# A change to a kernel

A Trainium2 kernel in Tile. Each change is traced through the code before it is run; then its result is given, and at the end why.

## The inputs

From the reference program:

~~~python
D_MODEL = 1024
BATCH = 1
SEQ = 1024
DEPTH = 1
PLE_DIM = 256
A_WIDTH = D_MODEL // 4
A_DK = 64
A_DV = 64
A_HEADS = A_WIDTH // A_DV
A_CHUNK = 16
B_WIDTH = D_MODEL // 4
B_CH = 64
B_GROUPS = B_WIDTH // B_CH
B_CHUNK = 128
C_WIDTH = D_MODEL // 2
C_NOPE = 64
C_ROPE = 32
C_V = 64
C_HEADS = C_WIDTH // C_V
C_Q_RANK = 384
C_KV_RANK = 256
Q_BLOCK = 128
ROPE_THETA = 10000.0
MIX_WIDTH = A_WIDTH + B_WIDTH + C_WIDTH
IN_SIZES = (A_WIDTH, A_WIDTH, A_WIDTH, A_WIDTH, B_WIDTH, B_WIDTH, C_Q_RANK, C_KV_RANK, C_ROPE)
IN_COLS = sum(IN_SIZES)
IN_SPLITS = tuple(int(s) for s in np.cumsum(IN_SIZES)[:-1])
D_FF = int(math.ceil(8 * D_MODEL / 3 / 256)) * 256
LN_EPS = 1e-5
RMS_EPS = 1e-6
DEEPNORM_ALPHA = (2 * DEPTH) ** 0.25
DEEPNORM_BETA = (8 * DEPTH) ** -0.25
kernel_name = "hybrid_hgrn2_sgu_mla_deepnorm"
_first_inputs = setup_inputs
_narrow_inputs = setup_inputs
~~~

The reference program's inputs, by name, type and shape:

~~~text
x: float32 [1, 1024, 1024]
p: float32 [1, 1, 1024, 256]
positions: int32 [1, 1024]
ln_in_g: float32 [1024]
ln_in_b: float32 [1024]
w_in: float32 [1, 1024, 2208]
hgrn_lb_logits: float32 [1, 256]
hgrn_norm_g: float32 [1, 256]
sgu_ln_g: float32 [1, 256]
sgu_ln_b: float32 [1, 256]
sgu_w_s: float32 [1, 4, 128, 128]
sgu_b_s: float32 [1, 4, 128]
mla_q_norm_g: float32 [1, 384]
mla_w_uq: float32 [1, 384, 768]
mla_kv_norm_g: float32 [1, 256]
mla_w_ukv: float32 [1, 256, 1024]
w_out: float32 [1, 1024, 1024]
ln1_g: float32 [1, 1024]
ln1_b: float32 [1, 1024]
w_gate_up: float32 [1, 1024, 5632]
w_down: float32 [1, 2816, 1024]
ple_w_gate: float32 [1, 1024, 1024]
ple_w_proj: float32 [1, 256, 1024]
ln2_g: float32 [1, 1024]
ln2_b: float32 [1, 1024]
~~~

## The kernel

This version passes the check below. Parts that the changes do not touch are left out, as marked.

~~~python
import math
from contextlib import ExitStack
import numpy as np
import concourse.bass as bass
import concourse.tile as tile
from concourse import mybir
F32 = mybir.dt.float32
F32R = mybir.dt.float32r
BF16 = mybir.dt.bfloat16
I32 = mybir.dt.int32
AF = mybir.ActivationFunctionType
ALU = mybir.AluOpType
AX = mybir.AxisListType
P = 128
S = 1024
D = 1024
NT = S // P
NK = D // P
FF = 2816
NF = FF // P
LN_EPS = 1e-5
RMS_EPS = 1e-6
ALPHA = 2.0 ** 0.25
QSCALE = 96.0 ** -0.5
NEG = -1e30
LEVELS = (1, 2, 4, 8, 16, 32, 64)
INV2PI = 1.0 / (2.0 * math.pi)
PIECES = []
# ... lines 29 to 36 left out
def build(tc, A, out):
    nc = tc.nc
    ctx = ExitStack()
    with ctx:
        cp = ctx.enter_context(tc.tile_pool(name="cp", bufs=1))
        wpool = ctx.enter_context(tc.tile_pool(name="wpool", bufs=1))
        xp = ctx.enter_context(tc.tile_pool(name="xp", bufs=1, reuse_waits="tile"))
        front = ExitStack()
        mp = front.enter_context(tc.tile_pool(name="mp", bufs=1, reuse_waits="tile"))
        pp = front.enter_context(tc.tile_pool(name="pp", bufs=1, space=bass.MemoryType.PSUM, reuse_waits="tile"))
        dp = ctx.enter_context(tc.tile_pool(name="dp", bufs=1, space=bass.MemoryType.DRAM))
        uid = [0]
        def nm(s):
            uid[0] += 1
            return f"{s}_{uid[0]}"
        def pg(shape=(P, 1024), dt=F32, n="pg"):
            return mp.tile(list(shape), dt, tag="pg", name=nm(n), bufs=8)
        def big(shape, dt=F32, n="big"):
            return mp.tile(list(shape), dt, tag="big", name=nm(n), bufs=4)
        def hslot(shape, dt=F32R, n="hs"):
            return mp.tile(list(shape), dt, tag="hs", name=nm(n), bufs=4)
        def smt(tag, bufs):
            def f(shape, dt=F32, n=tag):
                return mp.tile(list(shape), dt, tag=tag, name=nm(n), bufs=bufs)
            return f
# ... lines 62 to 64 left out
        def ld(shape, dt=F32, n="ld"):
            return xp.tile(list(shape), dt, tag="X", name=nm(n), bufs=2)
        def sm(shape, dt=F32, n="sm"):
            return xp.tile(list(shape), dt, tag="XM", name=nm(n), bufs=2)
        def ti(tag, w=8, bufs=4):
            return cp.tile([P, w], F32, tag="ti" + tag, name=nm("ti" + tag), bufs=bufs)
        def psu(n="u"):
            return pp.tile([P, 1024], F32, tag="u", name=nm(n), bufs=2)
        def psb(n="b"):
            return pp.tile([P, 512], F32, tag="b", name=nm(n), bufs=2)
        def psc(n="c"):
            return pp.tile([P, 512], F32, tag="c", name=nm(n), bufs=1)
        def psd(n="d"):
            return pp.tile([P, 512], F32, tag="d", name=nm(n), bufs=1)
        def dram(shape, n):
            return dp.tile(list(shape), F32, name=nm(n))
        mm = nc.tensor.matmul
        act = nc.scalar.activation
        V = nc.vector
        G = nc.gpsimd
        dma = nc.sync.dma_start
        sdma = nc.scalar.dma_start
        def sub_lo(eng, lo, src, hi):
            eng.tensor_tensor(out=lo, in0=src, in1=hi, op=ALU.subtract)
        npage = [0]
        def wpage(src, w=1024, gain=None, spot=None):
            raw = wpool.tile([P, 1024], F32, tag="raw", name=nm("raw"), bufs=3)
            dma(out=raw[:, :w], in_=src)
            pool, tag, bufs = spot or (wpool, "W", 10)
            hi = pool.tile([P, 1024], F32R, tag=tag, name=nm("whi"), bufs=bufs)
            lo = pool.tile([P, 1024], F32R, tag=tag, name=nm("wlo"), bufs=bufs)
            npage[0] += 1
            if gain is None:
                nc.scalar.copy(out=hi[:, :w], in_=raw[:, :w])
                sub_lo(G if npage[0] % 4 == 0 else V, lo[:, :w], raw[:, :w], hi[:, :w])
            else:
                act(out=hi[:, :w], in_=raw[:, :w], func=AF.Copy, scale=gain)
                V.scalar_tensor_tensor(out=lo[:, :w], in0=raw[:, :w], scalar=gain, in1=hi[:, :w],
                                       op0=ALU.mult, op1=ALU.subtract)
            return hi, lo
        def const(name, shape, dt=F32):
            t = cp.tile(list(shape), dt, name=nm(name))
            dma(out=t, in_=A[name])
            return t
        mhalf = cp.tile([P, 8], F32, name="mhalf")
        G.memset(mhalf, -0.5)
        def rstd_of(r, var, eps, mul=1.0):
            G.tensor_scalar(out=r, in0=var, scalar1=mul, scalar2=eps, op0=ALU.mult, op1=ALU.add)
            G.tensor_tensor(out=r, in0=r, in1=mhalf[:, :r.shape[1]], op=ALU.pow)
        def ln_stats(src, width, tag):
            k = width // min(width, 512)
            w = width // k
            st = cp.tile([P, k, 6], F32, tag="bn" + tag, name=nm("bnst"), bufs=1)
            for i in range(k):
                V.bn_stats(out=st[:, i, :], in_=src[:, i * w:(i + 1) * w])
            t = ti(tag)
            V.bn_aggr(out=t[:, 0:2], in_=st)
            rstd_of(t[:, 2:3], t[:, 1:2], LN_EPS)
            return t
        def ln_apply(dst, src, t, g, b, eng=None):
            if eng is not None:
                V.scalar_tensor_tensor(out=t[:, 3:4], in0=t[:, 0:1], scalar=-1.0, in1=t[:, 2:3],
                                       op0=ALU.mult, op1=ALU.mult)
                act(out=dst, in_=src, func=AF.Identity, scale=t[:, 2:3], bias=t[:, 3:4])
                V.tensor_tensor(out=dst, in0=dst, in1=g, op=ALU.mult)
                eng.tensor_tensor(out=dst, in0=dst, in1=b, op=ALU.add)
                return
            V.scalar_tensor_tensor(out=dst, in0=src, scalar=t[:, 0:1], in1=g, op0=ALU.subtract, op1=ALU.mult)
            V.scalar_tensor_tensor(out=dst, in0=dst, scalar=t[:, 2:3], in1=b, op0=ALU.mult, op1=ALU.add)
        def to_hT(src, t, hThi, hTlo):
            ps = psu("hT")
            for k in range(NK):
                nc.tensor.transpose(out=ps[:, k * P:(k + 1) * P], in_=src[:, k * P:(k + 1) * P], identity=ident)
            v = ps.rearrange("p (k n) -> p k n", k=NK)
            c = (t % 4) * P
            dh = hThi[t // 4][:, :, c:c + P]
            nc.scalar.copy(out=dh, in_=v)
            V.tensor_tensor(out=hTlo[t // 4][:, :, c:c + P], in0=v, in1=dh, op=ALU.subtract)
        def new_hT():
            hi = [hslot([P, NK, 512], n="hThi") for _ in range(2)]
            lo = [hslot([P, NK, 512], n="hTlo") for _ in range(2)]
            return hi, lo
# ... lines 147 to 158 left out
        def ple_pair(k):
            hl = big([P, 2, S], F32R, n="pT")
            for pairs, name, hi, lo, eng in ((pT, "pT", hl[:, 0, :], hl[:, 1, :], V),
                                             (wp, "w_pp", pg(dt=F32R, n="wph"), pg(dt=F32R, n="wpl"), G)):
                raw = wpool.tile([P, 1024], F32, tag="raw", name=nm("raw"), bufs=3)
                dma(out=raw, in_=A[name][k])
                nc.scalar.copy(out=hi, in_=raw)
                sub_lo(eng, lo, raw, hi)
                pairs.append((hi, lo))
        def x_load(t):
            xt = pg(n="x")
            dma(out=xt, in_=A["x"][t])
            return xt
# ... lines 172 to 180 left out
        def ple(t, hf):
            ps = (psc, psd)[hf]("ple")
            c = slice(hf * 512, hf * 512 + 512)
            tc_ = slice(t * P, (t + 1) * P)
            for k in range(2):
                mm(ps, pT[k][0][:, tc_], wp[k][0][:, c], start=(k == 0), stop=False)
                mm(ps, pT[k][0][:, tc_], wp[k][1][:, c], start=False, stop=False)
                mm(ps, pT[k][1][:, tc_], wp[k][0][:, c], start=False, stop=(k == 1))
            o = smH([P, 512], n="plo")
            nc.scalar.copy(out=o, in_=ps)
            dma(out=pl_d[t][:, c], in_=o)
        def w_in_T(i):
            return wpage(A["w_inT"][i])
        def nat_mm(ps, t, pages, width):
            n = 0
            for (hi, lo, ks) in pages:
                for j, k in enumerate(ks):
                    th = hThi[t // 4][:, k, (t % 4) * P:(t % 4 + 1) * P]
                    tl = hTlo[t // 4][:, k, (t % 4) * P:(t % 4 + 1) * P]
                    wh = hi[:, j * width:(j + 1) * width]
                    wl = lo[:, j * width:(j + 1) * width]
                    mm(ps, th, wh, start=(k == 0), stop=False)
                    mm(ps, th, wl, start=False, stop=False)
                    mm(ps, tl, wh, start=False, stop=(k == NK - 1))
        def nat_pages(name, width, per):
            pages = []
            k = 0
            i = 0
            while k < NK:
                ks = list(range(k, min(k + per, NK)))
                hi, lo = wpage(A[name][i][:, :len(ks) * width], len(ks) * width)
                pages.append((hi, lo, ks))
                k += per
                i += 1
            return pages
        def x_tile(t):
            xt = xts[t] if t < len(xts) else x_load(t)
            mv = ln_stats(xt, D, "l")
            ln_apply(xt, xt, mv, lnin[:, 0, :], lnin[:, 1, :], V)
            dma(out=h_d[t], in_=xt)
            to_hT(xt, t, hThi, hTlo)
        ai_pages = nat_pages("w_ai", 512, 2)
        norm_g = cp.tile([P, 256], F32, name="norm_g")
        dma(out=norm_g, in_=A["rows256"][0:1, 2, :].partition_broadcast(P))
        for t in range(NT):
# ... lines 226 to 231 left out
            nc.scalar.copy(out=vg[:, :256], in_=ps[:, :256])
            act(out=vg[:, 256:], in_=ps[:, 256:], func=AF.Silu)
            G.tensor_tensor(out=vg[:, 256:], in0=vg[:, 256:], in1=norm_g, op=ALU.mult)
            dma(out=v_d[t // 2][:, t % 2, :], in_=vg[:, :256])
# ... lines 236 to 238 left out
        cmask = cp.tile([P, P], BF16, name="cmask")
        V.tensor_copy(out=cmask, in_=cmaskf)
        identb = cp.tile([P, P], BF16, name="identb")
        V.tensor_copy(out=identb, in_=ident)
        lbt = cp.tile([P, 8], F32, name="lbt")
        dma(out=lbt[:, 0:2], in_=A["lbl"])
        V.tensor_tensor(out=lbt[:, 2:4], in0=lbt[:, 0:2], in1=lbt[:, 0:2], op=ALU.subtract)
        act(out=lbt[:, 2:4], in_=lbt[:, 2:4], func=AF.Exp)
        V.reciprocal(out=lbt[:, 4:6], in_=lbt[:, 2:4])
        V.tensor_tensor(out=lbt[:, 4:6], in0=lbt[:, 4:6], in1=lbt[:, 2:4], op=ALU.mult)
# ... lines 249 to 251 left out
        invf = cp.tile([P, 16], F32, name="invf")
        dma(out=invf, in_=A["invf"][0:1, :].partition_broadcast(P))
        posf = cp.tile([P, NT], F32, name="posf")
        V.tensor_copy(out=posf, in_=pos_i)
        NP_ = len(PIECES)
# ... lines 257 to 266 left out
        U = big([P, 2 * NP_, P], n="U")
# ... lines 268 to 286 left out
        t4 = t3[:, :, None, :].to_broadcast([P, NT, 4, 16])
        act(out=C4[:, :, :, 0:16], in_=c4, func=AF.Sin)
        act(out=C4[:, :, :, 16:32], in_=c4, func=AF.Sin)
        act(out=S4[:, :, :, 0:16], in_=t4, func=AF.Sin)
        act(out=S4[:, :, :, 16:32], in_=t4, func=AF.Sin, scale=-1.0)
        CS = []
        for nmx, src in (("C", C4), ("S", S4)):
            ps = psu("CS")
            for t in range(NT):
                nc.tensor.transpose(out=ps[:, t * P:(t + 1) * P],
# ... lines 297 to 300 left out
        CT, ST = CS
        def T_mm(pss, page):
            hi, lo = page
            for k in range(NK):
                wh = hi[:, k * P:(k + 1) * P]
                wl = lo[:, k * P:(k + 1) * P]
                for hf in range(2):
                    mm(pss[hf], wh, hThi[hf][:, k, :], start=(k == 0), stop=False)
                    mm(pss[hf], wh, hTlo[hf][:, k, :], start=False, stop=False)
                for hf in range(2):
                    mm(pss[hf], wl, hThi[hf][:, k, :], start=False, stop=(k == NK - 1))
        Fg, Kg, Qg = [], [], []
        for g in range(2):
            f = pg(n="f")
            kk = pg(n="k")
            pu = psu("af")
            pss = [pu[:, 0:512], pu[:, 512:1024]]
            T_mm(pss, w_in_T(g))
            for hf in range(2):
                c = slice(hf * 512, hf * 512 + 512)
                act(out=f[:, c], in_=pss[hf], func=AF.Sigmoid)
            V.tensor_scalar(out=f, in0=f, scalar1=lbt[:, 2 + g:3 + g], scalar2=lbt[:, 6 + g:7 + g],
                            op0=ALU.mult, op1=ALU.add)
# ... lines 324 to 326 left out
        for g in range(2):
            q = big([P, 2, S], n="q")
            G.memset(q[0:64, 1, :], 0.0)
            G.memset(q[64:128, 0, :], 0.0)
            pu = psu("aq")
            pss = [pu[:, 0:512], pu[:, 512:1024]]
            T_mm(pss, w_in_T(2 + g))
            for hf in range(2):
                c = slice(hf * 512, hf * 512 + 512)
                for hh in range(2):
                    r = slice(hh * 64, hh * 64 + 64)
                    act(out=q[r, hh, c], in_=pss[hf][r, :], func=AF.Silu)
            Qg.append(q)
        mski = sm([P, 64 * len(LEVELS)], I32, n="mski")
        dma(out=mski, in_=A["lmask"])
        masks = cp.tile([P, 64 * len(LEVELS)], mybir.dt.uint8, name="masks")
        V.tensor_copy(out=masks, in_=mski)
        Sc = [big([P, 4, 4, P], n="S") for _ in range(2)]
        for tp in range(4):
            ps = psu("dg")
            for tt in range(2):
                t = tp * 2 + tt
# ... lines 349 to 355 left out
        HF = S // 2
# ... lines 357 to 361 left out
        T = [[Fg[g][:, hf * HF:(hf + 1) * HF] for hf in range(2)] for g in range(2)]
        Tl = [pg(n="Tl") for _ in range(2)]
        Toff = 0
        for li, l in enumerate(LEVELS):
            nb = 64 // l
            n = HF // (2 * l)
            for hf in range(2):
                ps = psu("lv")
                for tt in range(4):
                    t = hf * 4 + tt
# ... lines 372 to 393 left out
        def put_mix(src, t, nt, k0, psf, smf):
            w = nt * 256
            ps = psf("mx")
            for j in range(2 * nt):
                nc.tensor.transpose(out=ps[:, j * P:(j + 1) * P], in_=src[:, j * P:(j + 1) * P], identity=ident)
            m = smf([P, 512], n="m")
            nc.scalar.copy(out=m[:, :w], in_=ps[:, :w])
            for j in range(nt):
                dma(out=mix_d[t // 4][t % 4 + j, :, k0:k0 + 2, :],
                    in_=m[:, j * 256:(j + 1) * 256].rearrange("p (k n) -> p k n", k=2))
        kvs = pg([P, NT, 2, 64], n="kvs")
        for tp in range(4):
            vv = ld([P, 2, 256], n="vk")
            dma(out=vv, in_=v_d[tp])
            pk = psc("kE")
            for tt in range(2):
                t = 2 * tp + tt
# ... lines 411 to 414 left out
            nc.scalar.copy(out=kE, in_=pk)
            pv = psc("kv")
            for tt in range(2):
                for g in range(2):
# ... lines 419 to 430 left out
        for t in range(NT):
            ps = psb("cq")
            nat_mm(ps[:, :384], t, q_pages, 384)
            cn = sm([P, 384], n="cn")
            ss = ti("c")
            act(out=cn, in_=ps[:, :384], func=AF.Square, accum_out=ss[:, 0:1])
            r = ss[:, 1:2]
            rstd_of(r, ss[:, 0:1], RMS_EPS, 1.0 / 384)
            act(out=cn, in_=ps[:, :384], func=AF.Copy, scale=r)
            dma(out=cn_d[t][:, 0:384], in_=cn)
        sgp = pg(n="sgp")
# ... lines 442 to 452 left out
        def hgrn_out(tp):
# ... lines 454 to 456 left out
            dma(out=gg, in_=g_d[tp])
            po = psc("ho")
            for tt in range(2):
                t = 2 * tp + tt
# ... lines 461 to 467 left out
            o = smH([P, 512], n="os")
            ss = ti("h", 16)
            for h in range(8):
                c = slice(h * 64, h * 64 + 64)
                act(out=o[:, c], in_=po[:, c], func=AF.Square, accum_out=ss[:, h:h + 1])
            r = ss[:, 8:16]
            rstd_of(r, ss[:, 0:8], RMS_EPS, 1.0 / 64)
            o3 = o.rearrange("p (h v) -> p h v", h=8)
            V.tensor_tensor(out=o3, in0=po.rearrange("p (h v) -> p h v", h=8), in1=r[:, :, None].to_broadcast([P, 8, 64]), op=ALU.mult)
            V.tensor_tensor(out=o, in0=o, in1=gg.rearrange("p t c -> p (t c)"), op=ALU.mult)
            put_mix(o, 2 * tp, 2, 0, psu, smH)
        def sgu(t):
            ps = psb("gb")
            nat_mm(ps, t, b_pages, 512)
            uv = smS([P, 512], n="uv")
            act(out=uv, in_=ps, func=AF.Gelu)
            mv = ln_stats(uv[:, 256:], 256, "g")
            ln_apply(uv[:, 256:], uv[:, 256:], mv, sgu_g, sgu_b)
            pz = psd("z")
            for c in range(4):
                mm(pz[:, c * 64:(c + 1) * 64], wsT[:, c, :], uv[:, 256 + c * 64:256 + (c + 1) * 64],
                   start=True, stop=True)
            for c in range(4):
                V.scalar_tensor_tensor(out=uv[:, c * 64:(c + 1) * 64], in0=pz[:, c * 64:(c + 1) * 64],
                                       scalar=bsT[:, c:c + 1], in1=uv[:, c * 64:(c + 1) * 64],
                                       op0=ALU.add, op1=ALU.mult)
            put_mix(uv, t, 1, 2, psd, smX)
        for tp in range(4):
            hgrn_out(tp)
# ... lines 497 to 499 left out
        for t in range(NT):
            ps = psb("ck")
            nat_mm(ps[:, :288], t, k_pages, 288)
            cn = sm([P, 288], n="cn")
            ss = ti("c")
            act(out=cn[:, :256], in_=ps[:, :256], func=AF.Square, accum_out=ss[:, 0:1])
            r = ss[:, 1:2]
            rstd_of(r, ss[:, 0:1], RMS_EPS, 1.0 / 256)
            act(out=cn[:, :256], in_=ps[:, :256], func=AF.Copy, scale=r)
            V.tensor_copy(out=cn[:, 256:288], in_=ps[:, 256:288])
            dma(out=cn_d[t][:, 384:672], in_=cn)
# ... lines 511 to 514 left out
        ckT = hslot([P, 2, 2, S], n="ckT")
        kraw = pg(n="kraw")
        perm = ld([P, P], n="perm")
        dma(out=perm, in_=A["perm"])
        for t in range(NT):
            cn = pg(n="cnl")
            dma(out=cn[:, :672], in_=cn_d[t])
            ps = psu("ct")
            for k in range(6):
                w = P if k < 5 else 32
                nc.tensor.transpose(out=ps[:w, k * P:(k + 1) * P], in_=cn[:, k * P:k * P + w], identity=ident)
            c = slice(t * P, (t + 1) * P)
# ... lines 527 to 532 left out
            for src, dh, dl in parts:
                nc.scalar.copy(out=dh, in_=src)
            nc.scalar.copy(out=kraw[:32, c], in_=ps[:32, 640:768])
            for src, dh, dl in parts:
                V.tensor_tensor(out=dl, in0=src, in1=dh, op=ALU.subtract)
        def cq_of(a, k, c):
            return cqT[k][:, a, c]
        def ck_of(a, k, c):
            return ckT[:, a, k, c]
        def lat_T(pss, pages, col, cT, nk):
            for k in range(nk):
                hi, lo = pages[k]
                wh, wl = hi[:, col:col + P], lo[:, col:col + P]
                for hf in range(2):
                    c = slice(hf * 512, hf * 512 + 512)
                    mm(pss[hf], wh, cT(0, k, c), start=(k == 0), stop=False)
                    mm(pss[hf], wh, cT(1, k, c), start=False, stop=False)
                for hf in range(2):
                    c = slice(hf * 512, hf * 512 + 512)
                    mm(pss[hf], wl, cT(0, k, c), start=False, stop=(k == nk - 1))
        def put_T(pss, dst):
            for hf in range(2):
                hl = pg([P, 2, 512], F32R, n="phl")
                nc.scalar.copy(out=hl[:, 0, :], in_=pss[hf])
                V.tensor_tensor(out=hl[:, 1, :], in0=pss[hf], in1=hl[:, 0, :], op=ALU.subtract)
                dma(out=dst[:, :, hf * 512:hf * 512 + 512], in_=hl.bitcast(F32))
        ukv = [wpage(A["w_ukv"][k], gain=gkv[:, k:k + 1]) for k in range(2)]
        uq = [wpage(A["w_uq"][k], 768, gain=gq[:, k:k + 1]) for k in range(3)]
        V2 = [hslot([P, 4, 1024], n="V2") for _ in range(2)]
        for t in range(NT):
            ps = psb("v")
            for k in range(2):
                hi, lo = ukv[k]
                th, tl = ck_of(0, k, slice(t * P, (t + 1) * P)), ck_of(1, k, slice(t * P, (t + 1) * P))
                mm(ps, th, hi[:, 512:], start=(k == 0), stop=False)
                mm(ps, th, lo[:, 512:], start=False, stop=False)
                mm(ps, tl, hi[:, 512:], start=False, stop=(k == 1))
            v4 = V2[t // 4][:, t % 4].rearrange("p (h two v) -> p h two v", two=2, v=64)
            p3 = ps.rearrange("p (h v) -> p h v", v=64)
            nc.scalar.copy(out=v4[:, :, 0, :], in_=p3)
            V.tensor_tensor(out=v4[:, :, 1, :], in0=p3, in1=v4[:, :, 0, :], op=ALU.subtract)
        def rotate(src, n, hf, dst):
            c = slice(hf * 512, hf * 512 + 512)
            a = smS([P, 512], n="ra")
            b = smH([P, 512], n="rb")
            V.tensor_tensor(out=b[:n], in0=src, in1=ST[:n, c], op=ALU.mult)
            V.tensor_tensor(out=a[:n], in0=src, in1=CT[:n, c], op=ALU.mult)
            pw = (psc, psd)[hf]("rot")
            mm(pw[:n], perm[:n, :n], b[:n], start=True, stop=True)
            V.tensor_tensor(out=a[:n], in0=pw[:n], in1=a[:n], op=ALU.add)
            hl = pg([P, 2, 512], F32R, n="rhl")
            nc.scalar.copy(out=hl[:n, 0, :], in_=a[:n])
            sub_lo(G, hl[:n, 1, :], a[:n], hl[:n, 0, :])
            dma(out=dst[:, :, c], in_=hl[:n].bitcast(F32))
        def qk_load(h):
            qk = hslot([P, 4, S], n="qk")
            r0 = (h % 2) * 64
            r1 = (h % 4) * 32
            dma(out=qk[64:96, 0:2, :].bitcast(F32), in_=qr_d[h // 4][r1:r1 + 32])
            dma(out=qk[0:64, 2:4, :].bitcast(F32), in_=kn_d[h // 2][r0:r0 + 64])
            dma(out=qk[64:96, 2:4, :].bitcast(F32), in_=kr_d)
            dma(out=qk[0:64, 0:2, :].bitcast(F32), in_=qn_d[h // 2][r0:r0 + 64])
            return qk
        def q_rope(j):
            pu = psu("qa")
            pa = [pu[:, 0:512], pu[:, 512:1024]]
            lat_T(pa, uq, 512 + j * P, cq_of, 3)
            for hf in range(2):
                rotate(pa[hf], P, hf, qr_d[j])
        def k_nope(i):
            pss = [psb("kn"), psb("kn")]
            lat_T(pss, ukv, i * P, ck_of, 2)
            put_T(pss, kn_d[i])
        def q_nope(i):
            pu = psu("qn")
            pss = [pu[:, 0:512], pu[:, 512:1024]]
            lat_T(pss, uq, i * P, cq_of, 3)
            put_T(pss, qn_d[i])
        q_rope(0)
        k_nope(0)
        q_nope(0)
        for hf in range(2):
            rotate(kraw[:32, hf * 512:hf * 512 + 512], 32, hf, kr_d)
        qks = [qk_load(0)]
        q_rope(1)
        for i in range(1, 4):
            k_nope(i)
            q_nope(i)
        npt = [0]
        wo = []
        def mix_first():
            r = []
            for u in range(2):
                hi = (ld, sm)[u]([P, 4, P], F32R, n="mixh")
                lo = (ld, sm)[u]([P, 4, P], F32R, n="mixl")
                mr = lo.bitcast(F32)
                dma(out=mr, in_=mix_d[0][0][:, 4 * u:4 * u + 4])
                nc.scalar.copy(out=hi, in_=mr)
                sub_lo(V, lo, mr, hi)
                r.append((hi, lo))
            return [[r[k // 4][a][:, k % 4] for k in range(NK)] for a in range(2)]
        for h in range(8):
            if h >= 2 and len(wo) < 5:
                wo.append(wpage(A["w_out"][len(wo)]))
            if h < 7:
                qks.append(qk_load(h + 1))
            qk = qks[h]
            r0 = (h % 2) * 64
            for ix, i in enumerate((1, 0, 2, 3)):
                PTh = big([P, 8, 256], F32R, n="PTh")
                PTl = big([P, 8, 256], F32R, n="PTl")
                for c in range(2):
                    qb = 2 * i + c
                    n = (qb + 1) * P
                    ps = psu("sc")
                    qs = slice(qb * P, n)
                    np_ = (n + 511) // 512
                    wp = 320 if n == 640 else min(n, 512)
                    for pc in range(np_):
                        a0 = pc * wp
                        a1 = min(n, a0 + wp)
                        lastp = pc == np_ - 1
                        o = ps[:, pc * 512:pc * 512 + a1 - a0]
                        mm(o, qk[0:96, 0, qs], qk[0:96, 2, a0:a1], start=True, stop=False)
                        mm(o, qk[0:96, 0, qs], qk[0:96, 3, a0:a1], start=False, stop=False)
                        if lastp:
                            mm(o[:, a1 - a0 - P:a1 - a0], identb, cmask, start=False, stop=False)
                        mm(o, qk[0:96, 1, qs], qk[0:96, 2, a0:a1], start=False, stop=True)
                    pv = ps.rearrange("p (a n) -> p a n", a=2)[:, :, :320] if n == 640 else ps[:, :n]
                    m = ti("am", 1)
                    V.tensor_reduce(out=m, in_=pv, axis=AX.XY if n == 640 else AX.X, op=ALU.max, negate=True)
                    pr = pg(n="P")
                    prv = pr[:, :n].rearrange("p (a n) -> p a n", a=2) if n == 640 else pr[:, :n]
                    ss = ti("as", 1)
                    act(out=prv, in_=pv, func=AF.Exp, bias=m, scale=1.0, accum_out=ss)
                    rc = ti("ar", 1)
                    V.reciprocal(out=rc, in_=ss)
                    G.tensor_scalar(out=pr[:, :n], in0=pr[:, :n], scalar1=rc, scalar2=1.0, op0=ALU.mult, op1=ALU.mult)
                    for j0 in range(0, qb + 1, 4):
                        j1 = min(qb + 1, j0 + 4)
                        npt[0] += 1
                        pt = (psb if npt[0] % 3 else psc)("pt")
                        for j in range(j0, j1):
                            nc.tensor.transpose(out=pt[:, (j - j0) * P:(j - j0 + 1) * P],
# ... lines 677 to 682 left out
                if ix % 2 == 0:
                    pa = psd("av")
                co = (i % 2) * 256
                nj = 2 * i + 2
                for j in range(nj):
                    c0 = P if j == nj - 1 else 0
                    vs = V2[j // 4][:, j % 4, h * P:(h + 1) * P]
                    mm(pa[:, co + c0:co + 256], vs, PTh[:, j, c0:], start=(j == 0), stop=False)
# ... lines 691 to 704 left out
        def split(hi, lo, src):
            nc.scalar.copy(out=hi, in_=src)
            sub_lo(V, lo, src, hi)
        mid = ExitStack()
        sp = ctx.enter_context(tc.tile_pool(name="sp", bufs=1, reuse_waits="tile"))
        hb = ctx.enter_context(tc.tile_pool(name="hb", bufs=1, reuse_waits="tile"))
        pb = mid.enter_context(tc.tile_pool(name="pb", bufs=1, space=bass.MemoryType.PSUM, reuse_waits="tile"))
        def s2k(n):
            return sp.tile([P, 512], F32, tag="S", name=nm(n), bufs=3)
        def act_tile(shape, n):
            return sp.tile(list(shape), F32, tag="act", name=nm(n), bufs=3)
        def hb_tile(shape, n):
            return hb.tile(list(shape), F32R, tag="HB", name=nm(n), bufs=16)
        class Block:
            def __init__(self, n, new=None):
                self.t = [[(new or hb_tile)([P, 2, 512], n) for _ in range(2)] for _ in range(2)]
            def at(self, part, k, c=slice(None)):
                return self.t[part][k // 2][:, k % 2, c]
            def fill(self, src, c):
                for u in range(2):
                    split(self.t[0][u][:, :, c], self.t[1][u][:, :, c], src[:, 2 * u:2 * u + 2])
        def ps_(tag, n):
            return pb.tile([P, 512], F32, tag=tag, name=nm(n), bufs=2)
        op_ctx = ExitStack()
        op = op_ctx.enter_context(tc.tile_pool(name="op", bufs=1, reuse_waits="tile"))
        ln1 = op.tile([P, 2, D], F32, tag="ln1", name="ln1t", bufs=1)
        HB = {(i, j): Block(f"B{i}{j}") for j in range(2) for i in range(2)}
        def mix_load(t):
            mx = op.tile([P, 2, NK, P], F32R, tag="mix", name=nm("mixT"), bufs=2)
            mr = mx[:, 1].bitcast(F32)
            dma(out=mr, in_=mix_d[t // 4][t % 4])
            nc.scalar.copy(out=mx[:, 0], in_=mr)
            sub_lo(V, mx[:, 1], mr, mx[:, 0])
            return [[mx[:, a, k] for k in range(NK)] for a in range(2)]
        def h_transposed(t, h1):
            for hf in range(2):
                cs = slice(hf * 512, hf * 512 + 512)
                ah = s2k("ah")
                act(out=ah, in_=h1[:, cs], func=AF.Copy, scale=ALPHA)
                dma(out=ah_d[t][:, cs], in_=ah)
            pt = pb.tile([P, 1024], F32, tag="T", name=nm("hT"), bufs=1)
# ... lines 746 to 756 left out
        for t in range(NT):
            hx = act_tile([P, D], "hx")
            mx = mix0 if t == 0 else mix_load(t)
            dma(out=hx, in_=h_d[t])
            if t == 0:
                dma(out=ln1[:, 0, :], in_=A["ln1"][0:1, :].partition_broadcast(P))
                dma(out=ln1[:, 1, :], in_=A["ln1"][1:2, :].partition_broadcast(P))
            h1 = op.tile([P, D], F32, tag="h1", name=nm("h1"), bufs=2)
# ... lines 765 to 780 left out
            mv = ln_stats(h1, D, "l")
            ln_apply(h1, h1, mv, ln1[:, 0, :], ln1[:, 1, :], G if t < 6 else V)
            waiting = (t, h1)
        raw7 = h_transposed(*waiting)
        op_ctx.close()
        gu_ctx = ExitStack()
        gu = gu_ctx.enter_context(tc.tile_pool(name="gu", bufs=1, reuse_waits="tile"))
        def t2(tag, bufs, n=None):
            return gu.tile([P, 512], F32, tag=tag, name=nm(n or tag), bufs=bufs)
        TB = {}
        nsum = [0]
        def sums_of_h(c4, rb=None):
            c = slice(c4 * P, (c4 + 1) * P)
            def load(t):
                nsum[0] += 1
                raw = (gu.tile([P, NK, P], F32, tag="st", name=nm("hTl"), bufs=2) if nsum[0] % 3 else
                       act_tile([P, NK, P], "hTl"))
                dma(out=raw, in_=hT_d[t])
                return raw
# ... lines 800 to 802 left out
            def diff(i, a, b):
                d = s2k("t").rearrange("p (k n) -> p k n", n=P)
                V.tensor_tensor(out=d, in0=a, in1=b, op=ALU.subtract)
                TB[i].fill(d, c)
                return d
            diff(3, rb[:, 4:8], rb[:, 0:4])
            t1 = diff(1, rb[:, 0:4], ra[:, 0:4])
            s2 = diff(2, rb[:, 4:8], t1)
            diff(4, ra[:, 4:8], s2)
        for i in (1, 2, 4):
            TB[i] = Block(f"T{i}", lambda shape, n: gu.tile(list(shape), F32R, tag="TB", name=nm(n), bufs=12))
        def gate_mm(ps, wq, lhs):
            for k in range(NK):
                w = [wq[k // 2][a][:, (k % 2) * 512:(k % 2) * 512 + 512] for a in range(2)]
                mm(ps, lhs(0, k), w[0], start=(k == 0), stop=False)
                mm(ps, lhs(0, k), w[1], start=False, stop=False)
                mm(ps, lhs(1, k), w[0], start=False, stop=(k == NK - 1))
        wq = [wpage(A["w_pg"][u]) for u in range(4)]
        for n, t in enumerate((4, 5, 6, 7, 0, 1, 2, 3)):
            pl = t2("cp", 3, "pl")
            dma(out=pl, in_=pl_d[t][:, :512])
            hx = ld([P, 512], n="hx")
            dma(out=hx, in_=ah_d[t][:, :512])
            ps = ps_("ZYW"[n % 3], "pgt")
            c = slice((t % 4) * P, (t % 4 + 1) * P)
            gate_mm(ps, wq, lambda part, k: HB[k // 4, t // 4].at(part, k % 4, c))
            sg = sm([P, 512], n="sg")
            act(out=sg, in_=ps, func=AF.Sigmoid)
            V.tensor_tensor(out=sg, in0=pl, in1=sg, op=ALU.mult)
            V.tensor_tensor(out=sg, in0=hx, in1=sg, op=ALU.add)
            dma(out=r_d[t], in_=sg)
            if n == 3:
                TB[3] = Block("T3")
            if n >= 3 and n < 7:
                sums_of_h(*((3, raw7), (0,), (1,), (2,))[n - 3])
        HOP = {1: HB[0, 0], 2: HB[1, 0], 3: HB[1, 1], 4: TB[4], 5: TB[1], 6: TB[2], 7: TB[3]}
        def wpair(src, pool=None, tag="W", bufs=10):
            w = (pool or wpool).tile([P, 2, 512], F32R, tag=tag, name=nm("wp"), bufs=bufs)
            split(w[:, 0, :], w[:, 1, :], src)
            return w
        def block_sums(a11, a12, a21, a22, sign, new):
            s1 = new("s1")
            s2 = new("s2")
            s3 = new("s3")
            s4 = new("s4")
            if sign > 0:
                G.tensor_tensor(out=s1, in0=a21, in1=a22, op=ALU.add)
                G.tensor_tensor(out=s2, in0=s1, in1=a11, op=ALU.subtract)
                G.tensor_tensor(out=s3, in0=a11, in1=a21, op=ALU.subtract)
                G.tensor_tensor(out=s4, in0=a12, in1=s2, op=ALU.subtract)
                return {1: a11, 2: a12, 7: s3, 6: s2, 4: a22, 5: s1, 3: s4}
            G.tensor_tensor(out=s1, in0=a12, in1=a11, op=ALU.subtract)
            G.tensor_tensor(out=s2, in0=a22, in1=s1, op=ALU.subtract)
            G.tensor_tensor(out=s3, in0=a22, in1=a12, op=ALU.subtract)
            G.tensor_tensor(out=s4, in0=a21, in1=s2, op=ALU.subtract)
            return {1: a11, 2: a21, 7: s3, 6: s2, 4: s4, 5: s1, 3: a22}
        ORDER = (1, 2, 6, 7, 5, 4, 3)
        BANK = {1: "Y", 6: "Y", 5: "Y", 3: "Y", 2: "Z", 7: "W", 4: "W"}
        OPENS = (1, 2, 7)
        def first_sums():
            pair = [act_tile([P, 2, 512], "s") for _ in range(2)]
            free = [pair[k // 2][:, k % 2] for k in range(4)]
            return lambda n: free.pop(0)
        class Group:
            def __init__(self, f):
                self.f = f
                pages = []
                for src in (A["w_gu"][f], A["w_gu"][NF + f]):
                    raw = wpool.tile([P, 1024], F32, tag="raw", name=nm("raw"), bufs=3)
                    dma(out=raw, in_=src)
                    pages.append(raw)
                g, u = pages
                ops = block_sums(g[:, :512], g[:, 512:], u[:, :512], u[:, 512:], 1, s2k if f else first_sums())
                self.w = {m: wpair(ops[m]) for m in ORDER}
                self.ps = {}
                self.x = act_tile([P, 1024], "x")
            def product(self, m):
                bank = BANK[m]
                if m in OPENS:
                    self.ps[bank] = ps_(bank, bank)
                o = self.ps[bank]
                w, b = self.w[m], HOP[m]
                for k in range(4):
                    ks = slice(k * P, (k + 1) * P)
                    mm(o, w[:, 0, ks], b.at(0, k), start=(m in OPENS and k == 0), stop=False, skip_group_check=True)
                    mm(o, w[:, 0, ks], b.at(1, k), start=False, stop=False, skip_group_check=True)
                    mm(o, w[:, 1, ks], b.at(0, k), start=False, stop=(k == 3), skip_group_check=True)
                x = self.x
                if m in (1, 7, 6):
                    c = t2("cp", 3)
                    nc.scalar.copy(out=c, in_=o)
                    setattr(self, f"c{m}", c)
                elif m == 2:
                    self.g0 = ld([P, 512], n="g")
                    V.tensor_tensor(out=self.g0, in0=o, in1=self.c1, op=ALU.add)
                    act(out=self.g0, in_=self.g0, func=AF.Silu)
                elif m == 4:
                    V.tensor_tensor(out=x[:, :512], in0=o, in1=self.c6, op=ALU.add)
                    V.tensor_tensor(out=x[:, :512], in0=x[:, :512], in1=self.g0, op=ALU.mult)
                elif m == 5:
                    V.tensor_tensor(out=x[:, 512:], in0=o, in1=self.c7, op=ALU.add)
                elif m == 3:
                    g1 = ld([P, 512], n="g")
                    act(out=g1, in_=o, func=AF.Silu)
                    V.tensor_tensor(out=x[:, 512:], in0=x[:, 512:], in1=g1, op=ALU.mult)
        def down_operands(j, x0, x1):
            a11, a21, a12, a22 = x0[:, :512], x0[:, 512:], x1[:, :512], x1[:, 512:]
            s = {1: a11, 2: a12, 4: a22}
            def step(m, in0=None, in1=None, how=None):
                def run():
                    if in0 is not None:
                        a, b = (s[q] if isinstance(q, int) else q for q in (in0, in1))
                        s[m] = sm([P, 512], n="s")
                        G.tensor_tensor(out=s[m], in0=a, in1=b, op=how)
                    st = (hb_tile([P, 2, 2, 256], "st") if j == NF // 2 - 1 else
                          gu.tile([P, 2, 2, 256], F32R, tag="st", name=nm("st"), bufs=2))
                    sv = s[m].rearrange("p (q n) -> p q n", q=2)
                    split(st[:, :, 0, :], st[:, :, 1, :], sv)
                    sdma(out=a_d[j][m].rearrange("q p a n -> p q a n"), in_=st.bitcast(F32))
                return run
            return [step(5, a21, a22, ALU.add), step(1), step(6, 5, a11, ALU.subtract), step(2),
                    step(3, a12, 6, ALU.subtract), step(4), step(7, a11, a21, ALU.subtract)]
        CHUNKS = [(0, 1), (2, 3), (4, 5), (6, 7), (8, 9), (10,)]
        def a_load(js):
            at = [{}, {}]
            for p in range(2):
                for m in ORDER:
                    at[p][m] = hb_tile([P, len(js), 2, 256], "A")
                    for u, j in enumerate(js):
                        dma(out=at[p][m][:, u].bitcast(F32), in_=a_d[j][m][p])
            return at
        prev = None
        done = []
        steps = []
        def finish(g):
            g.product(3)
            done.append(g.x)
            if g.f % 2:
                steps.extend(down_operands(g.f // 2, done[-2], done[-1]))
        for f in range(NF):
            g = Group(f)
            g.product(1)
            if prev is not None:
                finish(prev)
            for m in ORDER[1:-1]:
                g.product(m)
                if steps:
                    steps.pop(0)()
            prev = g
        first = a_load(CHUNKS[0])
        finish(prev)
        for step in steps:
            step()
        gu_ctx.close()
        mid.close()
        dn_ctx = ExitStack()
        dn = dn_ctx.enter_context(tc.tile_pool(name="dn", bufs=1, reuse_waits="tile"))
        pd = dn_ctx.enter_context(tc.tile_pool(name="pd", bufs=1, space=bass.MemoryType.PSUM, reuse_waits="tile"))
        DBUFS = {"Y": 4, "Z": 2, "W": 2}
        r_t = [None] * NT
        nw = [0, 0]
        def d2(tag, bufs, n=None):
            return dn.tile([P, 512], F32, tag=tag, name=nm(n or tag), bufs=bufs)
        class Down:
            def __init__(self, i, at, bt, opens):
                self.i, self.at, self.bt, self.ps, self.opens = i, at, bt, {}, opens
                for t in (i, i + 4):
                    if r_t[t] is None:
                        r_t[t] = dn.tile([P, D], F32, tag="r", name=nm("r"), bufs=NT)
            def product(self, m):
                bank = BANK[m]
                if m in OPENS:
                    self.ps[bank] = pd.tile([P, 512], F32, tag=bank, name=nm("d" + bank), bufs=DBUFS[bank])
                o = self.ps[bank]
                cs = slice((self.i % 2) * P, (self.i % 2 + 1) * P)
                a = self.at[self.i // 2][m]
                n = len(self.bt)
                for k in range(n):
                    b = self.bt[k][m]
                    mm(o, a[:, k, 0, cs], b[:, 0, :], start=(m in OPENS and k == 0), stop=False, skip_group_check=True)
                    mm(o, a[:, k, 0, cs], b[:, 1, :], start=False, stop=False, skip_group_check=True)
                    mm(o, a[:, k, 1, cs], b[:, 0, :], start=False, stop=(k == n - 1), skip_group_check=True)
                r0, r1 = r_t[self.i], r_t[self.i + 4]
                r = {1: r0[:, :512], 2: r0[:, :512], 7: r1[:, 512:], 6: r1[:, :512], 4: r1[:, :512],
                     5: r1[:, 512:], 3: r0[:, 512:]}[m]
                if self.opens and m in (1, 7, 6):
                    nc.scalar.copy(out=r, in_=o)
                elif self.opens and m == 3:
                    V.tensor_copy(out=r, in_=o)
                elif m in (1, 7, 6):
                    nw[1] += 1
                    c = (ld if nw[1] % 7 < 2 else sm)([P, 512], n="cp") if nw[1] % 7 < 4 else d2("cp", 3)
                    nc.scalar.copy(out=c, in_=o)
                    G.tensor_tensor(out=r, in0=r, in1=c, op=ALU.add)
                else:
                    V.tensor_tensor(out=r, in0=r, in1=o, op=ALU.add)
        pending = []
        rest = [0, 4, 1, 5, 2, 6, 3, 7]
        def close_pair(pair):
            for d in pair:
                d.product(3)
        for ci, js in enumerate(CHUNKS):
            at, bt = first if ci == 0 else a_load(js), []
            for j in js:
                raws = []
                for f in (2 * j, 2 * j + 1):
                    raw = wpool.tile([P, 1024], F32, tag="raw", name=nm("raw"), bufs=3)
                    dma(out=raw, in_=A["w_dn"][f])
                    raws.append(raw)
                w0, w1 = raws
                ops = block_sums(w0[:, :512], w0[:, 512:], w1[:, :512], w1[:, 512:], -1, s2k)
                b = {}
                for m in ORDER:
                    nw[0] += 1
                    b[m] = wpair(ops[m]) if nw[0] % 16 < 10 else wpair(ops[m], dn, "WC", 6)
                bt.append(b)
            for pair in [(0, 1), (2, 3)]:
                pair = [Down(i, at, bt, ci == 0) for i in pair]
                for d in pair:
                    d.product(1)
                if pending:
                    close_pair(pending.pop())
                for m in ORDER[1:-1]:
                    for d in pair:
                        d.product(m)
                pending.append(pair)
                if rest and ci > 0:
                    for t in (rest.pop(0), rest.pop(0)):
                        rd = act_tile([P, D], "rd")
                        dma(out=rd[:, :512], in_=r_d[t])
                        dma(out=rd[:, 512:], in_=ah_d[t][:, 512:])
                        G.tensor_tensor(out=r_t[t], in0=r_t[t], in1=rd, op=ALU.add)
        ln2 = []
        for u in range(2):
            raw = act_tile([P, D], "ln2")
            dma(out=raw, in_=A["ln2"][u:u + 1, :].partition_broadcast(P))
            ln2.append(raw)
        wq = [wpage(A["w_pg"][4 + u], spot=(dn, "WC", 6) if u == 0 else None) for u in range(4)]
        def gate_load(t):
            hi, lo = (hb_tile([P, NK, P], "hs") for _ in range(2))
            hr = lo.bitcast(F32)
            dma(out=hr, in_=hT_d[t])
            nc.scalar.copy(out=hi, in_=hr)
            sub_lo(V, lo, hr, hi)
            return hi, lo
        def gate(t, hs):
            pl = ld([P, 512], n="pl")
            dma(out=pl, in_=pl_d[t][:, 512:])
            bank = "ZW"[t // 4]
            ps = pd.tile([P, 512], F32, tag=bank, name=nm("pgt"), bufs=DBUFS[bank])
            sg = sm([P, 512], n="sg")
            gate_mm(ps, wq, lambda part, k: hs[part][:, k])
            act(out=sg, in_=ps, func=AF.Sigmoid)
            return pl, sg
        def norm_of(t, pl, sg, on_act):
            r = r_t[t]
            rh = r[:, 512:]
            mv = ti("l")
            if not on_act:
                st = cp.tile([P, 2, 6], F32, tag="bnl", name=nm("bnst"), bufs=1)
                V.bn_stats(out=st[:, 0, :], in_=r[:, :512])
            V.tensor_tensor(out=sg, in0=pl, in1=sg, op=ALU.mult)
            V.tensor_tensor(out=rh, in0=rh, in1=sg, op=ALU.add)
            if on_act:
                junk = act_tile([P, D], "junk")
                act(out=junk, in_=r, func=AF.Identity, accum_out=mv[:, 4:5])
                act(out=mv[:, 0:1], in_=mv[:, 4:5], func=AF.Copy, scale=1.0 / D)
                act(out=mv[:, 5:6], in_=mv[:, 4:5], func=AF.Copy, scale=-1.0 / D)
                act(out=junk, in_=r, func=AF.Square, bias=mv[:, 5:6], scale=1.0, accum_out=mv[:, 6:7])
                rstd_of(mv[:, 2:3], mv[:, 6:7], LN_EPS, 1.0 / D)
            else:
                V.bn_stats(out=st[:, 1, :], in_=rh)
                V.bn_aggr(out=mv[:, 0:2], in_=st)
                V.tensor_scalar(out=mv[:, 1:2], in0=mv[:, 1:2], scalar1=1.0, scalar2=LN_EPS, op0=ALU.mult,
                                op1=ALU.add)
                G.tensor_tensor(out=mv[:, 2:3], in0=mv[:, 1:2], in1=mhalf[:, 0:1], op=ALU.pow)
            return t, mv
        def norm_out(t, mv):
            r = r_t[t]
            for hf in range(2):
                cs = slice(hf * 512, hf * 512 + 512)
                ln_apply(r[:, cs], r[:, cs], mv, ln2[0][:, cs], ln2[1][:, cs])
                dma(out=out[t][:, cs], in_=r[:, cs])
        TE = (0, 4, 1, 5, 2, 6, 3, 7)
# ... lines 1087 to 1114 left out
    def tpages(m):
        n = m.shape[1] // P
        return c(m.reshape(m.shape[0] // P, P, n, P).transpose(2, 1, 0, 3).reshape(n, P, -1))
    def npages(m, per):
        k, wd = m.shape[0] // P, m.shape[1]
        m = m.reshape(k, P, wd)
        n = -(-k // per)
        o = np.zeros((n, P, per * wd), f32)
        for i in range(n):
            for j in range(per):
                if i * per + j < k:
                    o[i, :, j * wd:(j + 1) * wd] = m[i * per + j]
        return o
# ... lines 1128 to 1165 left out
def kernel(**inputs):
    import concourse.bacc as bacc
    from concourse.bass_utils import run_bass_kernel_spmd
    arrays = _layout(inputs)
    nc = bacc.Bacc("TRN2", target_bir_lowering=False, num_devices=1)
    A = {n: nc.dram_tensor(f"in_{n}_dram", v.shape, mybir.dt.from_np(v.dtype), kind="ExternalInput").ap()
         for n, v in arrays.items()}
    out = nc.dram_tensor("out_0_dram", (NT, P, D), F32, kind="ExternalOutput").ap()
    with tile.TileContext(nc, schedule_with_timeline_sim=True) as tc:
        build(tc, A, out)
    r = run_bass_kernel_spmd(nc, [{f"in_{n}_dram": v for n, v in arrays.items()}], core_ids=[0])
    return r.results[0]["out_0_dram"].reshape(1, S, D)
~~~

## The check

Each version is built for the chip and then run in the instruction-level simulator with its race detector on. The run must end, and the outputs must be finite and agree with the reference within bounds. A version can fail by a data race, a semaphore race, a deadlock, NaN or inf, wrong values, a read of memory that it has not written, or a refusal by the build. The simulator fills memory that was never written with NaN and refuses most reads of bytes that still belong to an earlier tile. Tile gives a tile its slot at its first write; tiles of one tag take their slots in the order in which the code first writes them, while other ready work may be reordered; a deadlock over slots is found when the kernel is built. The race detector takes semaphore waits and drains, with what follows from them, as order. Queue order serves between TensorE's matmuls and transposes, except in the row-tile case below; on another engine it does not order a compute instruction's write after an earlier compute instruction's read, whatever the distance. It also counts as data races, when nothing orders them, two engines on one PSUM bank and 32-partition quadrant, reads included; two matmuls from different row tiles of one tiling mode into one bank and quadrant; and two Pool instructions in which different Q7 cores both read or both write the same 16 partitions, the cores being counted from each operand's start partition. A wait on an engine's compute instruction covers its earlier compute instructions. Most reads of SBUF or PSUM bytes last written under another tensor's name are refused, padding included.

## Change 1, to the kernel above

~~~diff
--- before.py
+++ after.py
@@ -604,8 +604,11 @@
             lat_T(pss, ukv, i * P, ck_of, 2)
             put_T(pss, kn_d[i])
         def q_nope(i):
-            pu = psu("qn")
-            pss = [pu[:, 0:512], pu[:, 512:1024]]
+            if i < 3:
+                pu = psu("qn")
+                pss = [pu[:, 0:512], pu[:, 512:1024]]
+            else:
+                pss = [psc("qn"), psd("qn")]
             lat_T(pss, uq, i * P, cq_of, 3)
             put_T(pss, qn_d[i])
         q_rope(0)
@@ -618,6 +621,8 @@
         for i in range(1, 4):
             k_nope(i)
             q_nope(i)
+        warm = ti("am", 1)
+        act(out=warm[:32, 0:1], in_=kraw[:32, S - 1:S], func=AF.Exp)
         npt = [0]
         wo = []
         def mix_first():
@@ -857,6 +862,7 @@
             G.tensor_tensor(out=s4, in0=a21, in1=s2, op=ALU.subtract)
             return {1: a11, 2: a21, 7: s3, 6: s2, 4: s4, 5: s1, 3: a22}
         ORDER = (1, 2, 6, 7, 5, 4, 3)
+        DORDER = (1, 2, 7, 6, 4, 5, 3)
         BANK = {1: "Y", 6: "Y", 5: "Y", 3: "Y", 2: "Z", 7: "W", 4: "W"}
         OPENS = (1, 2, 7)
         def first_sums():
@@ -922,11 +928,11 @@
                 return run
             return [step(5, a21, a22, ALU.add), step(1), step(6, 5, a11, ALU.subtract), step(2),
                     step(3, a12, 6, ALU.subtract), step(4), step(7, a11, a21, ALU.subtract)]
-        CHUNKS = [(0, 1), (2, 3), (4, 5), (6, 7), (8, 9), (10,)]
+        CHUNKS = [(0,), (1, 2), (3, 4), (5, 6), (7, 8), (9, 10)]
         def a_load(js):
             at = [{}, {}]
             for p in range(2):
-                for m in ORDER:
+                for m in DORDER:
                     at[p][m] = hb_tile([P, len(js), 2, 256], "A")
                     for u, j in enumerate(js):
                         dma(out=at[p][m][:, u].bitcast(F32), in_=a_d[j][m][p])
@@ -1012,7 +1018,7 @@
                 w0, w1 = raws
                 ops = block_sums(w0[:, :512], w0[:, 512:], w1[:, :512], w1[:, 512:], -1, s2k)
                 b = {}
-                for m in ORDER:
+                for m in DORDER:
                     nw[0] += 1
                     b[m] = wpair(ops[m]) if nw[0] % 16 < 10 else wpair(ops[m], dn, "WC", 6)
                 bt.append(b)
@@ -1022,7 +1028,7 @@
                     d.product(1)
                 if pending:
                     close_pair(pending.pop())
-                for m in ORDER[1:-1]:
+                for m in DORDER[1:-1]:
                     for d in pair:
                         d.product(m)
                 pending.append(pair)
~~~

### Trace

1. The diff in order.
   - `q_nope(3)` takes its two PSUM tiles from tags `c` and `d` (one bank each), not from the two-bank tag `u`.
   - `warm = ti("am", 1)` is new, with an Exp on ScalarE of `kraw[:32, 1023:1024]` into `warm[:32, 0:1]` (pool `cp`, tag `tiam`, 4 slots).
   - `DORDER = (1, 2, 7, 6, 4, 5, 3)` is new.
   - `CHUNKS` becomes `(0,)` and then five pairs.
   - `a_load` fills tag `HB` in `DORDER`.
   - The `w_dn` operands `b[m]` are made in `DORDER` (tags `W`, `WC`, `S`).
   - The products of `Down` run in `DORDER` (banks Y, Z, W).

2. `q_nope(3)`. `pss = [psc("qn"), psd("qn")]` gives two [128, 512] fp32 tiles, 2 KiB each, one bank each. `lat_T` writes `pss[0]` with `start=(k == 0)` and `pss[1]` likewise. The clear covers the written bank and quadrants, as the Trainium skill's PSUM page states, and the banks differ. k runs 0, 1, 2, and the stop falls on k=2. `put_T` then reads both with ScalarE and VectorE; Tile orders those after the matmuls.

3. Can the single slots of `c` and `d` lock? The earlier users are `pw` in `q_rope(1)`: hf=0 on `c` and hf=1 on `d`, each ended by the `tensor_tensor` that reads it. The later users are `pt` with `npt % 3 == 0` on `c` and `pa` on `d`, both after `put_T` in code order. Neither new tile waits on the other's release, since each sits under its own tag. The PSUM total stays 4 + 2 + 1 + 1 = 8 banks. This closes.

4. `warm`. Who wrote `kraw[:32, 1023]`? `nc.scalar.copy(out=kraw[:32, c], in_=ps[:32, 640:768])` at t=7 covers columns 896..1023, all under the name `kraw`. Source and destination are fp32 in SBUF from partition 0 with 32 partitions, which is legal for ScalarE. Exp without a bias already occurs on `lbt`. The input is an unrotated rope key of moderate size, and overflow needs about 88. Nothing reads `warm`.

5. Does the later read of `kraw` starve tag `pg` (8 slots)? The writes run cn0, kraw, cn1..cn7, then `phl`/`rhl`. In a strict ring the eighth tile after `kraw` would want its slot before `rotate(kraw...)` in code order, but slots come from whichever is free. After the old last read come only `rhl` (2) and then `phl` (2 per call, 12 in all), each freed by its own store. During `q_rope(0)`, `k_nope(0)` and `q_nope(0)` the same transients cycled with `kraw` held, and no long-lived `pg` tile is added before `warm`. The store of one transient never depends on `warm`. This closes.

6. Tag `tiam`. The first `m = ti("am", 1)` has three other slots, and the fifth tile waits for `warm`, which has only one accessor. Each `m` is written on all 128 partitions by `tensor_reduce` before `bias=m` reads it, so no byte left under `warm` is read.

7. Bank arithmetic in `Down`. Y held 1, 6, 5, 3 under `ORDER`; in `DORDER` the Y members still come as 1, 6, 5, 3. W members come as 7, 4, as before, and Z has 2 alone. The openers 1, 2, 7 each come first in their bank. The running sums are P1; P1+P6; P1+P6+P5; P1+P6+P5+P3; P7; P7+P4, identical to before.

8. First chunk, `opens=True`: does any add reach an unwritten quarter of `r`? Copy 1 writes `r0[:, :512]`, then 2 adds. Copy 7 writes `r1[:, 512:]`, then 5 adds. Copy 6 writes `r1[:, :512]`, then 4 adds, and 6 precedes 4. Copy 3 writes `r0[:, 512:]`. The `rd` additions start at ci=1, after `close_pair` has ended the chunk-0 pair (2, 3). `rest` empties over ci=1 and 2. All closed.

9. PSUM slots. Y: two open from the pending pair plus two new make 4 of 4. Z: 2 of 2. W: two, opened at 7 and done at 4 before the next pair's 7. No change in the peak.

10. `block_sums` with `s2k` (tag `S`, 3 slots) and four sums. First writes are s1, s2, s3, s4, so s4 needs a release. s2 is read by s4 itself and cannot be the one. The map gives 7: s3, 6: s2, 4: s4, 5: s1. Does the new order ask for s4 too early? `wpair(ops[7])` comes third and frees s3; s4 takes that slot; then `wpair(ops[4])` runs fifth. With 4 ahead of 5, s1 stays live, but the slot of s3 suffices. For the next `j`, s1' takes the slot of s2 after pair 6 and s4, and s2' the slot of s4 or s1. No cycle.

11. `W`/`WC`. `nw[0] % 16 < 10` gives 10 W and 6 WC in any 16 consecutive tiles. In a middle chunk the two m=3 tiles (7th and 14th) are held until the next pair's product 1, which needs new tiles 1 and 8. From old 7th to new 8th is exactly 16 tiles, so they fit. Chunk 0 has only 7, which is easier. At the end tiles 70 (W, 6) and 77 (WC, 13) may be held; `wq` wants 6 W and 2 WC, making 7 of 10 and 3 of 6.

12. `HB` (16 slots, 4 KiB by the `Block` tiles). The first `a_load` takes 14 tiles of 2 KiB. Before `finish(prev)`, `HB[1, 1]` holds 4, so tiles 13 and 14 wait for product 3, which needs no A tile. Then 7 `st` tiles cycle through two slots, each freed by its store. A later chunk: only `at[1][3]` of the old one is pending, so 15 are free for 14. Pair (0, 1) uses p=0 and pair (2, 3) p=1, and both are loaded.

13. Coverage of chunks: 1 + 2·5 = 11 values of j, 0..10, each once. `a_d[0]` is written early, and `a_d[10]` is now read in `(9, 10)`, after its stores in code order; Tile tracks that DRAM dependency. In `a[:, k, 0, cs]` k stays below `len(self.bt)`, equal to `len(js)`: 1 for chunk 0 and 2 after it. `first` matches chunk 0 since both use `CHUNKS[0]`.

14. Lines 1087 to 1114, which close the last pending pair, are left out; step 11 allows either order there. No fault has been found. The riskiest accesses are s4 on three `S` slots, closed by pair 7 preceding pair 4 in `DORDER`, and the add of product 4 into `r1[:, :512]`, closed by 6 preceding it. The longer life of `kraw` is closed by step 5. The forecast is a pass.

Verdict before the run: it passes the check (chance of passing: 91 in 100).

### Result

The version passed the check. It also gave the right result on a Trainium2 chip.

## Why change 1 passed

A near version read memory that it had not written, or went out of bounds:

~~~text
RuntimeError: Attempt to read data for sbuf tensor kraw_401_2618 (id: 257) accessed memory that's potentially conflicting with
  - k_172_921 (line 53, 
~~~

From that version to this one:

~~~diff
--- before.py
+++ after.py
@@ -623,5 +623,5 @@
             q_nope(i)
         warm = ti("am", 1)
-        act(out=warm, in_=kraw[:, S - 1:S], func=AF.Exp)
+        act(out=warm[:32, 0:1], in_=kraw[:32, S - 1:S], func=AF.Exp)
         npt = [0]
         wo = []
~~~

The place where it could most easily have broken is the new Exp on ScalarE. The only printed writer of `kraw` is `nc.scalar.copy(out=kraw[:32, c], in_=ps[:32, 640:768])`. Over eight trips it fills columns 0..1023, but only on partitions 0..31. The tile comes from `pg`, whose eight slots are shared, so partitions 32..127 still hold an earlier tile's bytes. The added `act(out=warm[:32, 0:1], in_=kraw[:32, S - 1:S], func=AF.Exp)` keeps to the written rows, and column 1023 is written at t=7.

The near version read `kraw[:, S - 1:S]`. Its message names `kraw_401_2618` as conflicting with `k_172_921`, a tile made by `kk = pg(n="k")` with the same tag. The two versions differ only in that line, so the row bound `:32` is what prevents the refusal. The deciding rule, that most reads of bytes last written under another tensor's name are refused, comes from the check's statement, and the message shows it for this read. `rotate(kraw[:32, ...], 32, hf, kr_d)` already kept to the same rows.

The near version is not run on a chip. Nothing printed reads `warm`, so its stale rows would probably reach no output.

The reorder holds too: each bank keeps its order of products, and 6 still precedes 4 into `r1[:, :512]`.

The trace in hindsight. The forecast was right. Step 4 decided it: it asked who wrote `kraw[:32, 1023]` and named the t=7 copy, with 32 partitions on both sides. It did not mention the stale rows 32..127.

Step 5 is false in one count. Its words "come only `rhl` (2)" should give 3: the last `rotate(kraw...)` call writes its own `rhl` after reading `kraw`, and `q_rope(1)` adds two. The 12 `phl` tiles are right, and the conclusion stands, since each transient is freed by its own store.

Step 14 ranked the fourth `S` sum and product 4 as riskiest; the near run failed at the `kraw` read. Steps 11 and 14 touched the left-out lines 1087 to 1114. The result settles the slot doubts of steps 3, 5 and 10 to 12.

To carry over. When a change adds a read of a tile in a shared tag, such as a warm-up activation, compare the partitions and columns it reads with those the tile's writers cover. A result that nobody uses does not excuse reading the other rows.
